# A change to a kernel

A Trainium2 kernel in raw Bass. Each change is traced through the code before it is run; then its result is given, and at the end why.

## The inputs

From the reference program:

~~~python
D_MODEL = 1024
BATCH = 1
SEQ = 256
DEPTH = 2
DEC_BATCH = 8
DEC_SEQ = 4
PAST_LEN = 1024
PAGE_SIZE = 128
HG_HEADS = 4
HG_DIM = 128
HG_WIDTH = HG_HEADS * HG_DIM
SSM_HEADS = 8
SSM_HEAD_DIM = 64
SSM_WIDTH = SSM_HEADS * SSM_HEAD_DIM
SSM_GROUPS = 2
SSM_STATE = 128
SSM_CONV = 4
SSM_CONV_DIM = SSM_WIDTH + 2 * SSM_GROUPS * SSM_STATE
ATT_WINDOWS = (128, 512, 2048)
ATT_DILATIONS = (1, 4, 16)
ATT_N_GROUPS = 3
ATT_HEADS = 4
ATT_HEAD_DIM = 64
ATT_WIDTH = ATT_HEADS * ATT_HEAD_DIM
ATT_KEYS = 128
ATT_BLOCK = 128
ATT_SCALE = ATT_HEAD_DIM ** -0.5
SCAN_CHUNK = 64
OFF_HG = 0
OFF_SSM = OFF_HG + 4 * HG_WIDTH
OFF_ATT = OFF_SSM + SSM_WIDTH + SSM_CONV_DIM + SSM_HEADS
OFF_GATE = OFF_ATT + ATT_N_GROUPS * 3 * ATT_WIDTH
N_IN = OFF_GATE + 3 * D_MODEL
D_FF = 11 * D_MODEL // 4
N_EXPERTS = 8
TOP_K = 2
D_FF_EXPERT = 7 * D_MODEL // 2
N_DENSE = (DEPTH + 1) // 2
N_MOE = DEPTH // 2
EPS = 1e-6
kernel_name = 'hybrid_hgrn2_ssd_dilated_decoder_step'
~~~

The reference program's inputs, by name, type and shape:

~~~text
x_prompt: float32 [1, 256, 1024]
x_sample: float32 [8, 4, 1024]
state_hgrn: float32 [2, 8, 4, 128, 128]
state_ssm: float32 [2, 8, 8, 64, 128]
state_conv: float32 [2, 8, 3, 1024]
cache_kv_w128: float32 [2, 8, 128, 2, 4, 64]
cache_kv_w512: float32 [2, 8, 512, 2, 4, 64]
cache_kv_w2048: float32 [2, 8, 1024, 2, 4, 64]
w_in: float32 [2, 1024, 8968]
mix_norm: float32 [2, 1024]
hgrn_lb_logits: float32 [2, 512]
hgrn_norm: float32 [2, 128]
ssm_conv_w: float32 [2, 4, 1024]
ssm_conv_b: float32 [2, 1024]
ssm_dt_bias: float32 [2, 8]
ssm_a_log: float32 [2, 8]
ssm_d: float32 [2, 8]
ssm_norm: float32 [2, 512]
att_q_norm: float32 [2, 3, 64]
att_k_norm: float32 [2, 3, 64]
w_out_hgrn: float32 [2, 512, 1024]
w_out_ssm: float32 [2, 512, 1024]
w_out_att: float32 [2, 256, 1024]
w_o: float32 [2, 1024, 1024]
ffn_norm: float32 [2, 1024]
w_ffn_up: float32 [1, 1024, 5632]
w_ffn_down: float32 [1, 2816, 1024]
w_router: float32 [1, 1024, 8]
w_moe_up: float32 [1, 8, 1024, 7168]
w_moe_down: float32 [1, 8, 3584, 1024]
~~~

## The kernel

This version passes the check below. Parts that the changes do not touch are left out, as marked.

~~~python
from contextlib import ExitStack
import concourse.bass as bass
from concourse import mybir
F32 = mybir.dt.float32
I32 = mybir.dt.int32
U32 = mybir.dt.uint32
ALU = mybir.AluOpType
ACT = mybir.ActivationFunctionType
AX = mybir.AxisListType
P = 128
D = 1024
KT = D // P
TP, DB, DS = 256, 8, 4
TS = DB * DS
T = TP + TS
DEPTH = 2
# ... lines 17 to 19 left out
TAIL = CONV - 1
NEXP = 8
# ... lines 22 to 32 left out
BLK = [(0, 128), (128, 128), (256, 32)]
LEVELS = [1, 2, 4, 8, 16, 32, 64, 128]
PADW = TAIL + TP
PADT = PADW + DB * (TAIL + DS)
CW = PADT - TAIL
SLAB = 2048
RING = 4
# ... lines 40 to 45 stand in the diff
NS_HG, NS_SSM, NS_AG, NS_OUT, NS_WO = 8, 6, 21, 5, 4
N_PROJ = 2 * (NS_HG + NS_SSM + NS_AG)
# ... lines 48 to 71 left out
def hybrid_decoder(nc, x_prompt, x_sample, state_hgrn, state_ssm, state_conv, cache_kv_w128, cache_kv_w512,
# ... lines 73 to 78 left out
    with ctx:
        def sb(name, shape, dt=F32):
            return ctx.enter_context(nc.sbuf_tensor(name, shape, dt))
        def sem(name):
            return ctx.enter_context(nc.semaphore(name))
        mem = sb("mem", [P, 18816 + 16384 + RING * SLAB])
        arena = mem[:, 0:18816]
        over = mem[:, 18816:18816 + 16384]
        ring = mem[:, 18816 + 16384:18816 + 16384 + RING * SLAB]
        slot = [ring[:, i * SLAB:(i + 1) * SLAB] for i in range(RING)]
        xT = sb("xT", [P, KT, T])
# ... lines 90 to 92 left out
        eslot = [mem[:, MOE0 + i * ESLAB:MOE0 + (i + 1) * ESLAB] for i in range(MRING)]
        def view(base, at, *shape):
            n = 1
            for s in shape:
                n *= s
            v = base[:, at:at + n]
            if len(shape) == 2:
                v = v.rearrange("p (a b) -> p a b", a=shape[0])
            elif len(shape) == 3:
                v = v.rearrange("p (a b c) -> p a b c", a=shape[0], b=shape[1])
            return v
# ... lines 104 to 156 left out
        whole = [view(arena, 4608, 9, 256), view(arena, 6912, 9, 256), view(hflat, 0, 9, 256),
                 view(arena, 11520, 9, 256), view(arena, 13824, 9, 256), view(arena, 16128, 9, 256)]
# ... lines 159 to 165 left out
        pT2 = view(arena, 9216 + 5 * P, 4, P)
        pTn = view(arena, 9216 + 9 * P, AG, P)
# ... lines 168 to 183 stand in the diff
        top = view(arena, 10008, 3, NEXP)
# ... lines 185 to 196 stand in the diff
        rounds = arena[0:1, 10832:10833].bitcast(I32)
        rstd = arena[:, 10836:10836 + T]
        assert 10836 + T <= MOE0
# ... lines 200 to 217 left out
        reset = sb("reset", [P, T])
# ... lines 219 to 225 stand in the diff
        hv = sb("hv", [SH, DEPTH, 3])
        wdt = sb("wdt", [P, KT, SH])
        dskip = sb("dskip", [P, DEPTH, 4])
# ... lines 229 to 232 left out
        bank = [ctx.enter_context(nc.psum_tensor(f"bank{i}", [P, 512], F32)) for i in range(8)]
        signals = {name: sem(name) for name in PER | FFN_PER}
        raised = dict.fromkeys(PER | FFN_PER, 0)
        def at(name, L, k=1):
            return signals[name], L * PER[name] + k
        def at_norm(name, L, which, k=1):
# ... lines 239 to 247 left out
        bank_filled = [sem(f"bank_filled{i}") for i in range(8)]
        bank_drained = [sem(f"bank_drained{i}") for i in range(8)]
        slab_in = [sem(f"slab_in{i}") for i in range(RING)]
        st_out = sem("st_out")
        ident_ready, consts_ready, vecs_in, x_in = map(sem, ("ident_ready", "consts_ready", "vecs_in", "x_in"))
        lb_ready, wdt_in, cstate_in, stored = map(sem, ("lb_ready", "wdt_in", "cstate_in", "stored"))
# ... lines 254 to 262 left out
        jobs, fills = {}, [0] * 8
        def job(key, b):
            assert key not in jobs, key
            jobs[key] = (b, fills[b])
            fills[b] += 1
# ... lines 268 to 400 left out
        for L in range(DEPTH):
            job(("vecs", L), 4)
        for L in range(DEPTH):
            job(("dskip", L), 4)
        for L in range(DEPTH):
            plan_mixer(L)
            if L == 0:
# ... lines 408 to 415 stand in the diff
        def drained(key):
            b, n = jobs[key]
            return bank_drained[b], n + 1
        def psum(key):
            return bank[jobs[key][0]]
# ... lines 421 to 462 left out
        for L in range(DEPTH):
            plan_slabs(L)
        first_slab = [0, NS_MIX + NS_DENSE]
        def slab(n, nr, w):
# ... lines 467 to 485 stand in the diff
            loop_raised[name] += 1
            return loop_signals[name], 1
        def expert(r, e):
            return r * NEXP + e
        def advance(eng, *names):
            for name in names:
                eng.sem_inc(loop_signals[name], LOOP[name])
        eslabs = []
        for part in ("A", "B"):
            steps = [(0, 2), (2, 2), (4, 2), (6, 2)] if part == "A" else [(0, 3), (3, 3), (6, 2)]
# ... lines 496 to 500 left out
        slab_here = [sem(f"slab_here{i}") for i in range(MRING)]
# ... lines 502 to 513 left out
        def _(sp):
# ... lines 515 to 524 left out
            def store(dst, src):
                sp.dma_start(dst, src).then_inc(stored, 16)
                stores[0] += 1
# ... lines 528 to 543 left out
            for L in range(DEPTH):
# ... lines 545 to 621 left out
                for g, dst in enumerate((p_kv128, p_kv512, p_kv2048)):
                    for b in range(2):
                        if g == 0 and b == 0:
                            continue
                        r = dst[L, 0].rearrange("w two h d -> w (two h d)")
                        store(r[(b * P if g else 0):(b * P if g else 0) + P, :], kvtok[:, b, g, :])
# ... lines 628 to 641 stand in the diff
                        if n >= MRING:
# ... lines 643 to 648 stand in the diff
                            w = 4 * (FA if kind[1] == "A" else FB)
# ... lines 650 to 660 stand in the diff
                sp.wait_ge(s0_in[i], 16 * 4 * DEPTH)
                sp.wait_ge(h0_in[i], 16 * 4 * DEPTH)
        @block.gpsimd
        def _(pool):
            count = [0]
            def step(ins):
                count[0] += 1
                ins.then_inc(pool_order, 1)
                pool.wait_ge(pool_order, count[0])
# ... lines 670 to 672 left out
            gp = nc.gpsimd
# ... lines 674 to 724 left out
            for L in range(DEPTH):
# ... lines 726 to 771 left out
                for m in range(KT):
                    for br in range(2):
# ... lines 774 to 779 stand in the diff
            opened = [0] * 8
            n_slab = [0]
            def open_bank(key):
                b, n = jobs[key]
                assert opened[b] == n, key
                opened[b] += 1
                if n > 0:
                    pe.wait_ge(bank_drained[b], n)
                return bank[b]
            def close_bank(ins, key):
                ins.then_inc(bank_filled[jobs[key][0]], 1)
            def put(out, lhsT, rhs, start=True, stop=True):
                return mm(out, lhsT, rhs, start=start, stop=stop, skip_group_check=True)
            def turn(out, in_):
                k, m = in_.shape
                if m == P:
                    return nc.tensor.transpose(out, in_, ident[0:k, 0:k])
                return put(out, in_, ident[0:k, 0:k])
# ... lines 798 to 836 left out
            def token_rows(key, src, blk, tiles, fourfold=True):
                t0, n = BLK[blk]
# ... lines 839 to 1279 left out
            def mixer(L):
# ... lines 1281 to 1333 left out
                        sample_heads(L, pair - 1)
# ... lines 1335 to 1340 stand in the diff
                    w = take_slab(KT, 256)
# ... lines 1342 to 1355 left out
            def router_tile(m):
                if m == 0:
                    pe.wait_ge(w_router_in, 16)
# ... lines 1359 to 1361 left out
                pe.wait_ge(router_x, m + 1)
# ... lines 1363 to 1367 left out
                pe.wait_ge(router_sq, m + 1)
# ... lines 1369 to 1373 left out
                for b, (t0, n) in enumerate(BLK):
                    key = ("htok", b, m // 4)
                    rows = open_bank(key) if m % 4 == 0 else psum(key)
# ... lines 1377 to 1379 left out
            def dense(L):
# ... lines 1381 to 1397 left out
                for m in range(KT):
                    acc = open_bank(("down", L, m))
                    for half in range(2):
                        w = take_slab(h, P)
                        for k in range(h):
                            if m == 0:
                                pe.wait_ge(*drained(("up", L, half * h + k, 1)))
# ... lines 1405 to 1417 left out
            pe.wait_ge(vecs_in, 16 * 14 * DEPTH)
            for L in range(DEPTH):
                acc = open_bank(("vecs", L))
                ins = turn(acc[:, 0:V_N], arena[0:V_N, 3 * D + P * L:3 * D + P * L + P])
                close_bank(ins, ("vecs", L))
            for L in range(DEPTH):
# ... lines 1424 to 1431 stand in the diff
                for c in range(b + 1):
                    rows = P if c < b else n
                    to = ones[0:P, 0:n] if c < b else causal[0:n, 0:n]
                    put(acc[0:n, 8 * b:8 * b + 8], to, chosen[0:rows, c, :], b == 0, False)
# ... lines 1436 to 1481 stand in the diff
                        kind, k0, nk = eslabs[n]
                        f = FA if kind[1] == "A" else FB
                        pe.wait_ge(*eslab_in(it, n))
                        w = eslab_view(n)
                        for i in range(nk):
                            k = k0 + i
                            strips = w[:, i, :].rearrange("p (j q c) -> p q j c", q=4, c=32)
# ... lines 1489 to 1495 stand in the diff
                        pe.wait_ge(*eslab_in(it, n))
                        w = eslab_view(n)
                        for i in range(4):
                            t = 4 * c + i
                            for b in range(TT):
                                for o in range(4):
                                    ins = put(bank[y_bank[b // 2]][32 * o:32 * o + 32, 256 * (b % 2):256 * (b % 2) + 256],
# ... lines 1503 to 1522 stand in the diff
                    for n in range(8, 11):
                        slab_product(n, gate_bank)
# ... lines 1525 to 1563 stand in the diff
            def step(ins):
                count[0] += 1
                ins.then_inc(act_order, 1)
                act.wait_ge(act_order, count[0])
# ... lines 1568 to 1573 left out
            def empty(ins, key):
                ins.then_inc(bank_drained[jobs[key][0]], 1)
                act.wait_ge(*drained(key))
            def fn(out, in_, f, **kw):
                return nc.scalar.activation(out, in_, f, **kw)
            def copy_out(out, key, src):
                act.wait_ge(*filled(key))
                empty(fn(out, src, ACT.Copy), key)
# ... lines 1582 to 1844 left out
            for L in range(DEPTH):
                vr = arena[:, 3 * D + P * L:3 * D + P * L + P]
                rows = [(V_MIX, mix_norm[L].rearrange("(a p) -> a p", p=P)),
# ... lines 1848 to 1866 left out
            for L in range(DEPTH):
# ... lines 1868 to 1871 left out
                empty(fn(vecs[:, L, V_SN:V_N], psum(key)[:, V_SN:V_N], ACT.Copy), key)
            for L in range(DEPTH):
# ... lines 1874 to 1884 stand in the diff
                ins.then_inc(router_sq, 1)
                act.wait_ge(router_sq, m + 1)
                if m == 5:
                    token_copies(0)
            step(fn(t_ln[:, 0:1], eps[:, :], ACT.Ln))
            key = ("sums", 0)
# ... lines 1891 to 1897 stand in the diff
            token_copies(1)
            act.wait_ge(top_apart, 1)
# ... lines 1900 to 1915 stand in the diff
                        ex, f, n = (exA, FA, done_after["gA"]) if part == "A" else (exB, FB, done_after["gB"])
                        act.wait_ge(*lat("m_slab", it, n))
# ... lines 1918 to 1938 stand in the diff
            ve = nc.vector
            def step(ins):
                count[0] += 1
                ins.then_inc(dve_order, 1)
                dve.wait_ge(dve_order, count[0])
# ... lines 1944 to 1946 left out
            def empty(ins, key):
                ins.then_inc(bank_drained[jobs[key][0]], 1)
                dve.wait_ge(*drained(key))
            def tt(out, a, b, op):
                return ve.tensor_tensor(out, a, b, op)
# ... lines 1952 to 1978 left out
            def hgrn_inputs(L):
# ... lines 1980 to 1998 left out
                dst = xpad[:, :, PADW:PADT].rearrange("p m (b c) -> p m b c", b=DB)[:, :, :, 0:TAIL]
# ... lines 2000 to 2279 left out
            def mixer(L):
# ... lines 2281 to 2343 left out
                    sample_heads(L, pair)
# ... lines 2345 to 2352 stand in the diff
                    say(tt(gates[:, m, :], gates[:, m, :], gates[:, 16 + m, :], ALU.add), "mixed_ready", L, m + 1)
                for m in range(KT):
# ... lines 2355 to 2363 left out
                    if L == DEPTH - 1:
                        g = V_FFN + m
                        ins = ve.tensor_scalar(hT[:, m, :], xT[:, m, :], vecs[:, L, g:g + 1], None, ALU.mult)
                        ins.then_inc(router_x, 1)
                        dve.wait_ge(router_x, m + 1)
# ... lines 2369 to 2484 left out
            step(tt(pick, iota[:, 0:NEXP].unsqueeze(1).unsqueeze(1).to_broadcast([P, 3, 2, NEXP]),
                    topf[:, :, 0:2].unsqueeze(3).to_broadcast([P, 3, 2, NEXP]), ALU.is_equal))
# ... lines 2487 to 2557 stand in the diff
                        ex, f, k0 = (exA, FA, 0) if part == "A" else (exB, FB, TT)
                        for b in range(TT):
                            x = ex[:, b, :]
                            dve.wait_ge(*lat("m_exp", it, k0 + b + 1))
                            sigmoid_times(x, x, bank[b][:, 0:f]).then_inc(*lup("m_gated"))
                    def hidden(part):
                        ex, f, k0 = (exA, FA, 0) if part == "A" else (exB, FB, TT)
                        dve.wait_ge(*lat("m_gated", it, k0 + TT))
                        dve.wait_ge(*lat("m_slab", it, done_after["u" + part]))
                        for b in range(TT):
                            halved(ex[:, b, :], ex[:, b, :], bank[3 + b][:, 0:f], ALU.mult).then_inc(*lup("m_hid"))
                        t0 = 0 if part == "A" else 4 * FA // P
                        for b in range(TT):
# ... lines 2571 to 2597 stand in the diff
        'cache_kv_w2048', 'w_in', 'mix_norm', 'hgrn_lb_logits', 'hgrn_norm', 'ssm_conv_w', 'ssm_conv_b',
# ... lines 2599 to 2604 left out
def kernel(**inputs):
# ... lines 2606 to 2611 left out
    for name in _INS:
        a = _np.ascontiguousarray(inputs[name])
        arrays[f"in_{name}_dram"] = a
        args.append(nc.dram_tensor(f"in_{name}_dram", a.shape, _mybir.dt.from_np(a.dtype), kind="ExternalInput").ap())
    for i, shape in enumerate(_OUTS):
        args.append(nc.dram_tensor(f"out_{i}_dram", shape, _mybir.dt.float32, kind="ExternalOutput").ap())
# ... lines 2618 to 2620 left out
~~~

## The check

Each version is built for the chip and then run in the instruction-level simulator with its race detector on. The run must end, and the outputs must be finite and agree with the reference within bounds. A version can fail by a data race, a semaphore race, a deadlock, NaN or inf, wrong values, a read of memory that it has not written, or a refusal by the build. The simulator fills memory that was never written with NaN and refuses most reads of bytes that still belong to an earlier tile.

## Change 1, to the kernel above

~~~diff
--- before.py
+++ after.py
@@ -40,6 +40,7 @@
 ESLAB = 4608
 MRING = 7
 CAP = 96
+OFF_END = 8192.0
 TT = CAP // 32
 FA, FB = 512, 384
 V_MIX, V_FFN, V_CW, V_CB, V_SN, V_HN, V_LB, V_QN, V_KN, V_N = 0, 8, 16, 48, 56, 60, 61, 65, 68, 71
@@ -168,16 +169,17 @@
         om = [view(over, 2304 + 512 * i, 2, 256) for i in range(2)]
         assert 14592 + AG * 4 * P == 16128 and NKEY + AG * P <= 1400
         qsq = yall[:, 4:8, :]
-        yrows = view(arena, 0, 3, D)
-        htok = view(arena, 6912, 3, D)
         xsq = view(arena, 4608, KT, T)
         hidT = view(arena, 0, TT, FE // P, 32)
-        PM_GAP = 10280 - 3456
-        Pm = [view(arena, 3456 + PM_GAP * i, 3, CAP) for i in range(2)]
-        Pm_pair = arena[:, 3456:3456 + 2 * PM_GAP].rearrange("p (e x) -> p e x", e=2)
-        Pc = view(arena, 3744, 3, TT, P)
-        Cm = view(arena, 4896, TT, T)
-        exB = view(arena, 5760, TT, FB)
+        hraw = view(arena, 3456, KT * CAP)
+        htok = view(arena, 6912, 3, D)
+        htokv = view(arena, 6912, 3, 4, KT * 32)
+        xrow = [xT[:, :, :].rearrange("p k t -> p (k t)")[:, D * b:D * b + D] for b in range(2)]
+        xrow.append(view(arena, 5888, D))
+        ylo = [eslot[0][:, 0:D], eslot[0][:, D:2 * D], eslot[1][:, 0:D]]
+        yhi = [eslot[0][:, 2 * D:3 * D], eslot[0][:, 3 * D:4 * D], eslot[1][:, D:2 * D]]
+        exB = view(arena, 4224, TT, FB)
+        assert 4224 + TT * FB <= 5888
         exA = view(hflat, 0, TT, FA)
         yb = view(hflat, TT * FA, TT, 256)
         lg = view(arena, 9984, 3, NEXP)
@@ -185,12 +187,16 @@
         topi = view(arena, 10032, 3, NEXP).bitcast(U32)
         topf = view(arena, 10056, 3, NEXP)
         chosen = view(arena, 10096, 3, NEXP)
-        comb = view(arena, 10120, 3, NEXP)
-        rank = view(arena, 10148, 3, NEXP)
-        rw = view(arena, 10176, 4, 3)
-        t_ln, t_rstd, t_root = (arena[:, 10192 + 4 * i:10195 + 4 * i] for i in range(3))
-        pick = view(arena, 10208, 3, 2, NEXP)
-        spread = view(arena, 10568, 3, NEXP)
+        rw = view(arena, 10120, 4, 3)
+        t_ln, t_rstd = (arena[:, 10132 + 4 * i:10135 + 4 * i] for i in range(2))
+        pick = view(arena, 10140, 3, 2, NEXP)
+        prod = view(arena, 10188, 3, 2, NEXP)
+        two = lambda i: view(arena, 10236 + 6 * i, 3, 2)
+        order2, first_slot, rank2, near, place, weight2, masked = (two(i) for i in range(7))
+        slot_row = two(7).bitcast(I32)
+        hi_7, hi_at = arena[:, 10284:10287], arena[:, 10287:10290]
+        slot_early, slot_late = arena[:, 10290:10293].bitcast(I32), arena[:, 10293:10296].bitcast(I32)
+        lo_a, lo_b = arena[:, 10296:10299], arena[:, 10299:10302]
         route = arena[:, 9984:10592]
         rcount = arena[0:1, 10764:10768]
         wr = view(arena, 10768, KT, NEXP)
@@ -219,7 +225,7 @@
         iota = sb("iota", [P, P])
         steps = sb("steps", [P, 5 * T])
         dts = steps[0:SH, :].rearrange("p (i t) -> p i t", i=5)
-        hg = [view(arena, 2688, KT, CAP), view(steps, 0, KT, CAP)]
+        hg = [view(arena, 2688, TT, KT, 32), view(steps, 0, TT, KT, 32)]
         kb_half = [v[0:64, 5:9, :] for v in whole] + [view(steps[0:64, :], 0, 4, 256), view(over[0:64, :], 1280, 4, 256)]
         vecs = sb("vecs", [P, DEPTH, V_N])
         lb = sb("lb", [P, DEPTH, 2, 4])
@@ -408,8 +414,8 @@
                 plan_dense(L)
         job(("rank", 0), 4)
         for b in range(3):
-            job(("y", b, 0), (0, 2, 0)[b])
-            job(("y", b, 1), (1, 7, 1)[b])
+            for k in range(2):
+                job(("xrow", b, k), ((5, 6), (7, 3), (0, 1))[b][k])
         def filled(key):
             b, n = jobs[key]
             return bank_filled[b], n + 1
@@ -467,19 +473,26 @@
             return slot[n % RING][:, 0:nr * w].rearrange("p (k n) -> p k n", k=nr)
         def tail4(v):
             return v.rearrange("p (b i) -> p b i", i=DS)
-        def load_rounds(eng):
+        xslots = nc.dram_tensor("xslots", (NEXP * CAP, D), F32).ap()
+        yslots = nc.dram_tensor("yslots", (NEXP * CAP, D), F32).ap()
+        def slots_of(v, e):
+            return [v[CAP * e:CAP * e + CAP, 256 * q:256 * q + 256].rearrange("(p b) c -> p b c", b=TT) for q in range(4)]
+        def load_rounds(eng, end):
             eng.wait_ge(rounds_ready, 1)
-            return eng.value_load(rounds, min_val=1, max_val=-(-T // CAP))
+            eng.reg_load(end, rounds)
         block = ctx.enter_context(nc.Block())
-        LOOP = dict(m_pick=1, m_sel=1, m_gathered=2, m_hg=4, m_turned=1, m_weights=TT, m_scattered=8, m_added=8,
-                    m_slab=21, m_exp=2 * TT, m_gated=2 * TT, m_hid=2 * TT, m_hidT=2 * TT, m_y=2)
+        LOOP = dict(m_hgT=1, m_slab=21, m_exp=2 * TT, m_gated=2 * TT, m_hid=2 * TT, m_hidT=2 * TT, m_y=2)
         loop_signals = {name: sem(name) for name in LOOP}
         loop_raised = dict.fromkeys(LOOP, 0)
-        (htok_zeroed, w_router_in, rounds_ready, rank_moved, dve_loop, top_apart, top_exp, chosen_ready, router_x,
-         router_sq, token_rstd) = map(
-            sem, ("htok_zeroed", "w_router_in", "rounds_ready", "rank_moved", "dve_loop", "top_apart", "top_exp",
-                  "chosen_ready", "router_x", "router_sq", "token_rstd"))
-        NDVE = 4 * NEXP + 7
+        (w_router_in, rounds_ready, dve_loop, top_apart, top_exp, chosen_ready, router_x, router_sq, token_rstd) = map(
+            sem, ("w_router_in", "rounds_ready", "dve_loop", "top_apart", "top_exp", "chosen_ready", "router_x",
+                  "router_sq", "token_rstd"))
+        (x_seeded, tok_half0, tok_half1, slots_ready, x_scattered, x_here, y_out, y_added, out_stored) = map(
+            sem, ("x_seeded", "tok_half0", "tok_half1", "slots_ready", "x_scattered", "x_here", "y_out", "y_added",
+                  "out_stored"))
+        lo_here = [sem(f"lo_here{b}") for b in range(3)]
+        hi_here = [sem(f"hi_here{b}") for b in range(3)]
+        NDVE = 9
         def lat(name, it, k):
             return loop_signals[name], (it + 1) * LOOP[name] + k
         def lup(name):
@@ -628,14 +641,17 @@
                 for g, dst in enumerate((s_kv128, s_kv512, s_kv2048)):
                     store(dst[L].rearrange("b i two h d -> (b i) (two h d)"), kvtok[0:TS, 2, g, :])
                 kv_out[L] = stores[0]
+                if L == 0:
+                    for i in range(3):
+                        sp.dma_start(xslots[TP * i:TP * i + TP, :], x_prompt[0]).then_inc(x_seeded, 16)
             weights_until(len(slabs) - 1)
             sp.wait_ge(*filled(("oT", DEPTH - 1)))
             sp.dma_start(wr, w_router[0].rearrange("(k p) e -> p k e", p=P)).then_inc(w_router_in, 16)
             weights_until(len(slabs))
             up_v = w_moe_up[0].rearrange("e (k p) n -> p e k n", p=P)
             down_v = w_moe_down[0].rearrange("e (k p) n -> p e k n", p=P)
-            nr = load_rounds(sp)
-            with sp.Fori(0, nr) as r:
+            end = sp.alloc_register("sp_rounds")
+            with sp.Fori(0, end) as r:
                 for e in range(NEXP):
                     it = expert(r, e)
                     for n, (kind, k0, nk) in enumerate(eslabs):
@@ -643,6 +659,8 @@
                             sp.wait_ge(*eslab_used(it, n - MRING))
                         else:
                             sp.wait_ge(*eslab_used(it - 1, n - MRING + len(eslabs)))
+                        if e == 0 and n == 4:
+                            sp.wait_ge(x_scattered, 96 * (r + 1))
                         if kind == "d":
                             src = down_v[:, e, k0:k0 + nk, :]
                         else:
@@ -650,11 +668,12 @@
                             col0 = (FE if kind[0] == "u" else 0) + (0 if kind[1] == "A" else 4 * FA)
                             src = up_v[:, e, k0:k0 + nk, col0:col0 + w]
                         sp.dma_start(eslab_view(n), src).then_inc(slab_here[n % MRING], 16)
-            for b, (t0, n) in enumerate(BLK):
-                dst = y_prompt[0, t0:t0 + n, :] if t0 < TP else y_sample.rearrange("b i d -> (b i) d")
-                for k in range(2):
-                    sp.wait_ge(*drained(("y", b, k)))
-                store(dst, yrows[0:n, b, :])
+                for b, (t0, n) in enumerate(BLK):
+                    dst = y_prompt[0, t0:t0 + n, :] if t0 < TP else y_sample.rearrange("b i d -> (b i) d")
+                    sp.wait_ge(y_added, 6 * r + 4 + b)
+                    sp.dma_start(dst, xrow[b][0:n, :]).then_inc(out_stored, 16)
+                sp.wait_ge(out_stored, 48 * (r + 1))
+                load_rounds(sp, end)
             sp.wait_ge(stored, 16 * stores[0])
             sp.wait_ge(st_out, 16 * 2 * DEPTH)
             for i in range(2):
@@ -774,6 +793,38 @@
                         pool.wait_ge(*drained(("out", L, br, m)))
                     say(gp.tensor_tensor(gates[:, m, :], gates[:, m, :], gates[:, 8 + m, :], ALU.add),
                         "two_summed", L, m + 1)
+            def put_rows(dst, slots, src):
+                return gp.indirect_dma_start(dst, bass.IndirectOffsetOnAxis(ap=slots, axis=0), src, None,
+                                             bounds_check=last_row, oob_is_err=False)
+            def get_rows(dst, slots, src):
+                return gp.indirect_dma_start(dst, None, src, bass.IndirectOffsetOnAxis(ap=slots, axis=0),
+                                             bounds_check=last_row, oob_is_err=False)
+            pool.wait_ge(token_rstd, 1)
+            pool.wait_ge(tok_half0, 3)
+            for b, (t0, n) in enumerate(BLK):
+                half = htokv[0:n, b, :, 0:P]
+                step(gp.tensor_tensor(half, half, t_rstd[0:n, b:b + 1].unsqueeze(2).to_broadcast([n, 4, P]), ALU.mult))
+            pool.wait_ge(tok_half1, 3)
+            pool.wait_ge(x_seeded, 48)
+            last_row = pool.alloc_register("last_row")
+            pool.reg_mov(last_row, NEXP * CAP - 1)
+            end = pool.alloc_register("pool_rounds")
+            with pool.Fori(0, end) as r:
+                pool.wait_ge(slots_ready, r + 1)
+                for b, (t0, n) in enumerate(BLK):
+                    for k in range(2):
+                        put_rows(xslots, slot_row[0:n, b, k:k + 1], htok[0:n, b, :]).then_inc(x_scattered, 16)
+                load_rounds(pool, end)
+                last = expert(r, NEXP - 1)
+                pool.wait_ge(y_out, 64 * last)
+                for b, (t0, n) in enumerate(BLK):
+                    if b != 1:
+                        pool.wait_ge(*lat("m_slab", last, 15 + b // 2))
+                    get_rows(ylo[b][0:n, :], slot_row[0:n, b, 0:1], yslots).then_inc(lo_here[b], 16)
+                    get_rows(yhi[b][0:n, :], slot_early[0:n, b:b + 1], yslots).then_inc(hi_here[b], 16)
+                pool.wait_ge(y_out, 64 * last + 64)
+                for b, (t0, n) in enumerate(BLK):
+                    get_rows(yhi[b][0:n, :], slot_late[0:n, b:b + 1], yslots).then_inc(hi_here[b], 16)
         @block.tensor
         def _(pe):
             mm = nc.tensor.matmul
@@ -1335,6 +1386,8 @@
                 sample_heads(L, 3)
                 pe.wait_ge(*drained(("att_o", L, 1)))
                 pe.wait_ge(*drained(("oT", L)))
+                if L == DEPTH - 1:
+                    pe.sem_inc(loop_signals["m_slab"], 16)
                 n_slab[0] += 4
                 proj_slab(L, [("out", L, 2, m) for m in range(KT)], 2, yall[:, 8:10, :])
                 for s in range(NS_WO):
@@ -1424,8 +1477,17 @@
                 mixer(L)
                 if L == 0:
                     dense(L)
+            def turn_rows(b):
+                t0, n = BLK[b]
+                for k in range(2):
+                    acc = open_bank(("xrow", b, k))
+                    for i in range(4):
+                        ins = turn(acc[0:n, P * i:P * i + P], xT[:, 4 * k + i, t0:t0 + n])
+                    close_bank(ins, ("xrow", b, k))
             pe.wait_ge(*drained(("wo", 1, KT - 1)))
-            advance(pe, "m_slab")
+            pe.sem_inc(loop_signals["m_slab"], LOOP["m_slab"] - 16)
+            turn_rows(0)
+            turn_rows(1)
             acc = open_bank(("rank", 0))
             pe.wait_ge(chosen_ready, 1)
             for b, (t0, n) in enumerate(BLK):
@@ -1436,46 +1498,15 @@
             for b, (t0, n) in enumerate(BLK):
                 ins = put(acc[0:1, 32:32 + NEXP], ones[0:n, 0:1], chosen[0:n, b, :], False, b == 2)
             close_bank(ins, ("rank", 0))
-            for k in range(6):
-                pe.wait_ge(*drained(("htok", k // 2, k % 2)))
+            turn_rows(2)
+            for b in range(3):
+                for k in range(2):
+                    pe.wait_ge(*drained(("xrow", b, k)))
+            pe.wait_ge(*drained(("htok", 2, 1)))
             pe.wait_ge(*drained(("rank", 0)))
-            advance(pe, "m_gathered", "m_turned", "m_scattered")
             gate_bank, up_bank, y_bank = (0, 1, 2), (3, 4, 5), (6, 7)
-            nr = load_rounds(pe)
-            def gather(it, banks, m0):
-                for i in range(2 * len(banks)):
-                    m = m0 + i
-                    acc = bank[banks[i // 2]][:, 2 * CAP * (i % 2):2 * CAP * (i % 2) + 2 * CAP]
-                    for b in range(3):
-                        ins = put(acc.rearrange("p (e c) -> p e c", e=2), htok[:, b, P * m:P * m + P],
-                                  Pm_pair[:, :, CAP * b:CAP * b + CAP], b == 0, b == 2)
-                    if i % 2:
-                        ins.then_inc(*lup("m_gathered"))
-            def gather_most(it):
-                pe.wait_ge(*lat("m_pick", it, 2))
-                pe.wait_ge(*lat("m_gated", it, 0))
-                gather(it, (0, 1, 2), 0)
-            def gather_rest(it):
-                pe.wait_ge(*lat("m_hg", it, 2))
-                gather(it, (0,), 6)
-            scatter_bank = up_bank + y_bank[0:1]
-            def scatter(it, j):
-                if j == 0:
-                    pe.wait_ge(*lat("m_weights", it, TT))
-                    pe.wait_ge(*lat("m_hid", it, 2 * TT))
-                    pe.wait_ge(*lat("m_y", it, 2))
-                for b in range(TT):
-                    for q in range(4):
-                        if j == 1 and b == 0:
-                            pe.wait_ge(*lat("m_added", it, q + 1))
-                        r = slice(32 * q, 32 * q + 32)
-                        ins = put(bank[scatter_bank[q]][:, 0:T], yb[r, b, P * j:P * j + P], Cm[r, b, :],
-                                  b == 0, b == TT - 1)
-                        if b == TT - 1:
-                            ins.then_inc(*lup("m_scattered"))
-            with pe.Fori(0, nr) as r:
-                gather_most(expert(r, 0))
-                gather_rest(expert(r, 0))
+            end = pe.alloc_register("pe_rounds")
+            with pe.Fori(0, end) as r:
                 for e in range(NEXP):
                     it = expert(r, e)
                     def slab_product(n, out):
@@ -1489,7 +1520,7 @@
                             for b in range(TT):
                                 for q in range(4):
                                     acc = bank[out[b]][32 * q:32 * q + 32, 0:f].rearrange("t (j c) -> t j c", c=32)
-                                    ins = put(acc, hg[e % 2][:, k, 32 * b:32 * b + 32], strips[:, q], k == 0, k == KT - 1)
+                                    ins = put(acc, hg[e % 2][:, b, k, :], strips[:, q], k == 0, k == KT - 1)
                         ins.then_inc(*lup("m_slab"))
                     def slab_down(n):
                         c = eslabs[n][1] // 4
@@ -1503,20 +1534,11 @@
                                               hidT[:, b, t, :], w[:, i, 256 * o:256 * o + 256],
                                               t == 0 and b % 2 == 0, t == 27)
                         ins.then_inc(*lup("m_slab"))
-                    if e % 2 == 0:
-                        pe.wait_ge(*lat("m_hg", it, 8))
+                    pe.wait_ge(*lat("m_hgT", it, 1))
+                    pe.wait_ge(*lat("m_gated", it - 1, 2 * TT))
                     for n in range(4):
                         slab_product(n, gate_bank)
-                        if n < 2 and e > 0:
-                            scatter(it - 1, n)
-                        if n == 2:
-                            pe.wait_ge(*lat("m_sel", it, 1))
-                            for b in range(TT):
-                                pe.wait_ge(*lat("m_added", it - 1, 5 + b))
-                                for tb, (t0, nt) in enumerate(BLK):
-                                    ins = turn(bank[up_bank[b]][:, t0:t0 + nt], Pc[0:nt, tb, b, :])
-                            ins.then_inc(*lup("m_turned"))
-                    pe.wait_ge(*lat("m_weights", it, TT))
+                    pe.wait_ge(*lat("m_hid", it - 1, 2 * TT))
                     for n in range(4, 8):
                         slab_product(n, up_bank)
                     pe.wait_ge(*lat("m_gated", it, TT))
@@ -1525,39 +1547,14 @@
                     pe.wait_ge(*lat("m_hid", it, TT))
                     for n in range(11, 14):
                         slab_product(n, up_bank)
-                    pe.wait_ge(*lat("m_added", it - 1, 8))
+                    pe.wait_ge(*lat("m_y", it - 1, 2))
                     pe.wait_ge(*lat("m_hidT", it, TT))
                     for n in range(14, 21):
                         slab_down(n)
-                        if n == 15 and e % 2 and e < NEXP - 1:
-                            gather_most(it + 1)
-                        if n == 18 and e % 2 and e < NEXP - 1:
-                            gather_rest(it + 1)
                         if n == 17:
                             pe.wait_ge(*lat("m_hidT", it, 2 * TT))
-                last = expert(r, NEXP - 1)
-                scatter(last, 0)
-                scatter(last, 1)
-            def turn_out(b, tiles):
-                t0, n = BLK[b]
-                for m in tiles:
-                    c = P * (m % 4)
-                    ins = turn(psum(("y", b, m // 4))[0:n, c:c + P], xT[:, m, t0:t0 + n])
-                    if m == 3:
-                        close_bank(ins, ("y", b, 0))
-                if tiles[-1] == KT - 1:
-                    close_bank(ins, ("y", b, 1))
-            pe.wait_ge(*lat("m_added", expert(nr - 1, NEXP - 1), 4))
-            for b in range(2):
-                for k in range(2):
-                    open_bank(("y", b, k))
-                turn_out(b, range(0, KT, 2))
-            pe.wait_ge(*lat("m_added", expert(nr - 1, NEXP - 1), 8))
-            for b in range(2):
-                turn_out(b, range(1, KT, 2))
-            for k in range(2):
-                open_bank(("y", 2, k))
-            turn_out(2, range(KT))
+                    if e == 0:
+                        load_rounds(pe, end)
         @block.scalar
         def _(act):
             count = [0]
@@ -1874,11 +1871,21 @@
                 mixer(L)
                 if L == 0:
                     dense(L)
-            act.wait_ge(htok_zeroed, 1)
             def token_copies(half):
                 for b, (t0, n) in enumerate(BLK):
                     key = ("htok", b, half)
-                    copy_out(htok[0:n, b, 512 * half:512 * half + 512], key, psum(key)[0:n, :])
+                    act.wait_ge(*filled(key))
+                    out = htokv[0:n, b, :, P * half:P * half + P].rearrange("t g (k f) -> t k g f", k=4)
+                    src = psum(key)[0:n, :].rearrange("t (k g f) -> t k g f", k=4, g=4)
+                    if half:
+                        ins = fn(out, src, ACT.Copy, scale=t_rstd[0:n, b:b + 1])
+                        ins.then_inc(tok_half1, 1)
+                        act.wait_ge(tok_half1, b + 1)
+                    else:
+                        ins = fn(out, src, ACT.Copy)
+                        ins.then_inc(tok_half0, 1)
+                        act.wait_ge(tok_half0, b + 1)
+                    act.sem_inc(bank_drained[jobs[key][0]], 1)
             for m in range(KT):
                 act.wait_ge(*drained(("wo", 1, m)))
                 ins = fn(xsq[:, m, :], xT[:, m, :], ACT.Square)
@@ -1891,7 +1898,6 @@
             act.wait_ge(*filled(key))
             step(fn(t_ln[:, 0:2], psum(key)[:, 0:2], ACT.Ln, scale=1.0 / D, bias=eps[:, :]))
             empty(fn(t_ln[0:TS, 2:3], psum(key)[0:TS, 2:3], ACT.Ln, scale=1.0 / D, bias=eps[0:TS, :]), key)
-            step(fn(t_root, t_ln, ACT.Exp, scale=0.5))
             ins = fn(t_rstd, t_ln, ACT.Exp, scale=-0.5)
             ins.then_inc(token_rstd, 1)
             act.wait_ge(token_rstd, 1)
@@ -1900,16 +1906,23 @@
             ins = fn(rw[:, 0, :], rw[:, 0, :], ACT.Exp)
             ins.then_inc(top_exp, 1)
             act.wait_ge(top_exp, 1)
-            advance(act, "m_hg", "m_exp", "m_y")
-            nr = load_rounds(act)
-            def gathered_out(it):
-                for i in range(4):
-                    act.wait_ge(*lat("m_gathered", it, i + 1))
-                    src = bank[i % 3][:, 0:4 * CAP].rearrange("p (m e c) -> p m e c", m=2, e=2)
-                    for x in range(2):
-                        fn(hg[x][:, 2 * i:2 * i + 2, :], src[:, :, x, :], ACT.Copy).then_inc(*lup("m_hg"))
-            with act.Fori(0, nr) as r:
-                gathered_out(expert(r, 0))
+            act.wait_ge(*filled(("xrow", 2, 1)))
+            for b, (t0, n) in enumerate(BLK):
+                for k in range(2):
+                    key = ("xrow", b, k)
+                    copy_out(xrow[b][0:n, 512 * k:512 * k + 512], key, psum(key)[0:n, :])
+            advance(act, "m_exp", "m_y")
+            end = act.alloc_register("act_rounds")
+            def load_rows(e):
+                for q, src in enumerate(slots_of(xslots, e)):
+                    act.dma_start(hraw[32 * q:32 * q + 32, :].rearrange("p (b c) -> p b c", b=TT), src).then_inc(x_here, 16)
+            def store_rows(e):
+                for q, dst in enumerate(slots_of(yslots, e)):
+                    act.dma_start(dst, yb[32 * q:32 * q + 32, :, :]).then_inc(y_out, 16)
+            with act.Fori(0, end) as r:
+                act.wait_ge(x_scattered, 96 * (r + 1))
+                act.wait_ge(*lat("m_hgT", expert(r, 0) - 1, 1))
+                load_rows(0)
                 for e in range(NEXP):
                     it = expert(r, e)
                     def gate_exp(part):
@@ -1918,21 +1931,20 @@
                         act.wait_ge(*lat("m_hidT", it - 1, TT if part == "A" else 2 * TT))
                         for b in range(TT):
                             fn(ex[:, b, :], bank[b][:, 0:f], ACT.Tanh, scale=0.5).then_inc(*lup("m_exp"))
-                    act.wait_ge(*lat("m_turned", it, 1))
-                    for b in range(TT):
-                        fn(Cm[:, b, :], bank[3 + b][:, 0:T], ACT.Copy).then_inc(*lup("m_weights"))
+                    if e < NEXP - 1:
+                        act.wait_ge(*lat("m_hgT", it, 1))
+                        load_rows(e + 1)
                     gate_exp("A")
                     gate_exp("B")
-                    if e % 2 and e < NEXP - 1:
-                        gathered_out(it + 1)
-                    act.wait_ge(*lat("m_scattered", it - 1, 8))
+                    if e == 0:
+                        load_rounds(act, end)
                     act.wait_ge(*lat("m_slab", it, done_after["d"]))
                     yf = yb.rearrange("p b n -> p (b n)")
                     fn(yf[:, 0:512], bank[6][:, :], ACT.Copy).then_inc(*lup("m_y"))
                     fn(yf[:, 512:768], bank[7][:, 0:256], ACT.Copy).then_inc(*lup("m_y"))
-            for b, (t0, n) in enumerate(BLK):
-                key = ("y", b, 0)
-                copy_out(yrows[0:n, b, 0:512], key, psum(key)[0:n, :])
+                    act.wait_ge(*lat("m_y", it, 2))
+                    store_rows(e)
+                    act.wait_ge(y_out, 64 * it + 64)
         @block.vector
         def _(dve):
             count = [0]
@@ -2345,8 +2357,6 @@
                 sample_output(L)
                 if L == DEPTH - 1:
                     step(ve.memset(route, 0.0))
-                    ve.memset(htok[:, 2, :], 0.0).then_inc(htok_zeroed, 1)
-                    dve.wait_ge(htok_zeroed, 1)
                 for m in range(KT):
                     gated(2, m)
                     dve.wait_ge(*at("two_summed", L, m + 1))
@@ -2487,71 +2497,73 @@
             ins = tt(chosen, pick[:, :, 0, :], pick[:, :, 1, :], ALU.add)
             ins.then_inc(chosen_ready, 1)
             dve.wait_ge(chosen_ready, 1)
+            step(tt(order2[:, :, 0], topf[:, :, 0], topf[:, :, 1], ALU.min))
+            step(tt(order2[:, :, 1], topf[:, :, 0], topf[:, :, 1], ALU.max))
+            step(tt(pick, iota[:, 0:NEXP].unsqueeze(1).unsqueeze(1).to_broadcast([P, 3, 2, NEXP]),
+                    order2.unsqueeze(3).to_broadcast([P, 3, 2, NEXP]), ALU.is_equal))
+            step(ve.tensor_scalar(first_slot, order2, float(CAP), OFF_END - 1, ALU.mult, ALU.add))
+            step(ve.tensor_scalar(hi_7, order2[:, :, 1], float(NEXP - 1), OFF_END, ALU.is_equal, ALU.mult))
             e1, den, p1, p2 = (rw[:, i, :] for i in range(4))
             step(tt(e1, top[:, :, 1], top[:, :, 0], ALU.subtract))
             dve.wait_ge(token_rstd, 1)
             ins = tt(e1, e1, t_rstd, ALU.mult)
             ins.then_inc(top_apart, 1)
             dve.wait_ge(top_apart, 1)
-            for i in range(2):
-                step(ve.memset(Pm[i][:, 2, :], 0.0))
+            def to_slots(step, done):
+                step(ve.tensor_scalar(near, rank2, 1.0, None, ALU.is_ge))
+                step(ve.scalar_tensor_tensor(near, rank2, float(CAP), near, ALU.is_le, ALU.mult))
+                step(tt(place, rank2, first_slot, ALU.add))
+                step(ve.scalar_tensor_tensor(slot_row, near, -OFF_END, place, ALU.mult, ALU.add))
+                step(tt(hi_at, place[:, :, 1], hi_7, ALU.add))
+                step(ve.scalar_tensor_tensor(slot_early, near[:, :, 1], -OFF_END, hi_at, ALU.mult, ALU.add))
+                step(ve.scalar_tensor_tensor(hi_at, place[:, :, 1], OFF_END, hi_7, ALU.add, ALU.subtract))
+                ins = ve.scalar_tensor_tensor(slot_late, near[:, :, 1], -OFF_END, hi_at, ALU.mult, ALU.add)
+                ins.then_inc(slots_ready, 1)
+                dve.wait_ge(slots_ready, done)
             key = ("rank", 0)
             dve.wait_ge(*filled(key))
-            step(tt(rank[:, 0:2, :], psum(key)[:, 0:16].rearrange("p (b e) -> p b e", b=2), chosen[:, 0:2, :], ALU.mult))
-            step(tt(rank[0:TS, 2, :], psum(key)[0:TS, 16:24], chosen[0:TS, 2, :], ALU.mult))
+            step(tt(prod[:, 0:2], psum(key)[:, 0:16].rearrange("p (b e) -> p b e", b=2).unsqueeze(2)
+                    .to_broadcast([P, 2, 2, NEXP]), pick[:, 0:2], ALU.mult))
+            step(tt(prod[0:TS, 2], psum(key)[0:TS, 16:24].unsqueeze(1).to_broadcast([TS, 2, NEXP]), pick[0:TS, 2], ALU.mult))
+            step(ve.tensor_reduce(rank2, prod, AX.X, ALU.add))
+            to_slots(step, 1)
             empty(ve.tensor_reduce(rcount[:, 0:1], psum(key)[0:1, 32:32 + NEXP], AX.X, ALU.max), key)
             step(ve.tensor_scalar(rcount[:, 1:2], rcount[:, 0:1], float(CAP), 1.0, ALU.is_gt, ALU.add))
             step(ve.scalar_tensor_tensor(rcount[:, 2:3], rcount[:, 0:1], 2.0 * CAP, rcount[:, 1:2], ALU.is_gt, ALU.add))
             ins = ve.tensor_copy(rounds, rcount[:, 2:3])
             ins.then_inc(rounds_ready, 1)
             dve.wait_ge(rounds_ready, 1)
-            advance(dve, "m_pick", "m_sel", "m_weights", "m_gated", "m_hid", "m_hidT", "m_added")
-            nr = load_rounds(dve)
-            def add_scattered(it):
-                for j in range(2):
-                    for q in range(4):
-                        m = 2 * q + j
-                        dve.wait_ge(*lat("m_scattered", it, 4 * j + q + 1))
-                        tt(xT[:, m, :], xT[:, m, :], bank[3 + q][:, 0:T], ALU.add).then_inc(*lup("m_added"))
-            with dve.Fori(0, nr) as r:
+            dve.wait_ge(top_exp, 1)
+            step(ve.tensor_scalar(den, e1, 1.0, None, ALU.add))
+            step(ve.reciprocal(p1, den))
+            step(tt(p2, p1, e1, ALU.mult))
+            step(tt(lo_a, topf[:, :, 0], topf[:, :, 1], ALU.is_lt))
+            step(tt(lo_b, topf[:, :, 0], topf[:, :, 1], ALU.is_gt))
+            step(tt(e1, lo_a, p1, ALU.mult))
+            step(tt(den, lo_b, p2, ALU.mult))
+            step(tt(weight2[:, :, 0], e1, den, ALU.add))
+            step(tt(e1, lo_b, p1, ALU.mult))
+            step(tt(den, lo_a, p2, ALU.mult))
+            step(tt(weight2[:, :, 1], e1, den, ALU.add))
+            for b in range(3):
+                dve.wait_ge(*drained(("xrow", b, 1)))
+            advance(dve, "m_hgT", "m_gated", "m_hid", "m_hidT")
+            end = dve.alloc_register("dve_rounds")
+            def add_expert(r, b, k, rows):
+                n = BLK[b][1]
+                ve.scalar_tensor_tensor(xrow[b][0:n, :], rows[b][0:n, :], masked[0:n, b, k:k + 1], xrow[b][0:n, :],
+                                        ALU.mult, ALU.add).then_inc(y_added, 1)
+            with dve.Fori(0, end) as r:
                 order = [0]
                 def lstep(ins):
                     order[0] += 1
                     ins.then_inc(dve_loop, 1)
                     dve.wait_ge(dve_loop, r * NDVE + order[0])
-                def weights():
-                    dve.wait_ge(top_exp, 1)
-                    lstep(ve.tensor_scalar(den, e1, 1.0, None, ALU.add))
-                    lstep(ve.reciprocal(den, den))
-                    lstep(tt(p1, den, t_root, ALU.mult))
-                    lstep(tt(p2, p1, e1, ALU.mult))
-                    lstep(tt(comb, pick[:, :, 0, :], p1.unsqueeze(2).to_broadcast([P, 3, NEXP]), ALU.mult))
-                    lstep(tt(spread, pick[:, :, 1, :], p2.unsqueeze(2).to_broadcast([P, 3, NEXP]), ALU.mult))
-                    lstep(tt(comb, comb, spread, ALU.add))
-                def pick_slots(it, e):
-                    for b, (t0, n) in enumerate(BLK):
-                        ins = ve.tensor_scalar(Pm[e % 2][0:n, b, :], iota[0:n, 1:CAP + 1], rank[0:n, b, e:e + 1],
-                                               t_rstd[0:n, b:b + 1], ALU.is_equal, ALU.mult)
-                        if b < 2:
-                            lstep(ins)
-                    ins.then_inc(*lup("m_pick"))
-                    dve.wait_ge(*lat("m_pick", it, 1))
-                def pick_pair(it, e):
-                    dve.wait_ge(*lat("m_gathered", it - 1, 2))
-                    pick_slots(it, e)
-                    pick_slots(it + 1, e + 1)
-                def weigh_slots(it, e):
-                    dve.wait_ge(*lat("m_turned", it - 1, 1))
-                    for b, (t0, n) in enumerate(BLK):
-                        ins = ve.tensor_scalar(Pc[0:n, b, :, :].rearrange("p b (q t) -> p b q t", q=4),
-                                               Pm[e % 2][0:n, b, :].rearrange("p (b t) -> p b t", b=TT).unsqueeze(2)
-                                               .to_broadcast([n, TT, 4, 32]), comb[0:n, b, e:e + 1], None, ALU.mult)
-                        if b < 2:
-                            lstep(ins)
-                    ins.then_inc(*lup("m_sel"))
-                pick_pair(expert(r, 0), 0)
-                weights()
-                weigh_slots(expert(r, 0), 0)
+                def turn_expert(it, e):
+                    dve.wait_ge(x_here, 64 * (it + 1))
+                    ve.transpose(hg[e % 2].rearrange("p b k t -> p (b k t)"), hraw).then_inc(*lup("m_hgT"))
+                turn_expert(expert(r, 0), 0)
+                lstep(tt(masked, weight2, near, ALU.mult))
                 for e in range(NEXP):
                     it = expert(r, e)
                     def gate(part):
@@ -2571,27 +2583,24 @@
                             dve.wait_ge(*lat("m_hid", it, k0 + b + 1))
                             ve.transpose(hidT[:, b, t0:t0 + f // 32, :].rearrange("p j t -> p (j t)"), ex[:, b, :]
                                          ).then_inc(*lup("m_hidT"))
-                    if e > 0:
-                        add_scattered(it - 1)
                     gate("A")
-                    if e % 2 and e < NEXP - 1:
-                        pick_pair(it + 1, e + 1)
                     if e < NEXP - 1:
-                        weigh_slots(it + 1, e + 1)
+                        turn_expert(it + 1, e + 1)
                     hidden("A")
                     gate("B")
                     hidden("B")
+                    if e == 0:
+                        load_rounds(dve, end)
+                for b in range(3):
+                    dve.wait_ge(lo_here[b], 16 * (r + 1))
+                    add_expert(r, b, 0, ylo)
+                for b in range(3):
+                    dve.wait_ge(hi_here[b], 32 * (r + 1))
+                    dve.wait_ge(y_added, 6 * r + b + 1)
+                    add_expert(r, b, 1, yhi)
+                lstep(ve.tensor_scalar(rank2, rank2, float(-CAP), None, ALU.add))
+                to_slots(lstep, r + 2)
                 assert order[0] == NDVE, order
-                add_scattered(expert(r, NEXP - 1))
-                dve.wait_ge(*lat("m_sel", expert(r, NEXP - 1), 1))
-                for b, (t0, n) in enumerate(BLK):
-                    ve.tensor_scalar(rank[0:n, b, :], rank[0:n, b, :], float(-CAP), None, ALU.add
-                                     ).then_inc(rank_moved, 1)
-                dve.wait_ge(rank_moved, r * 3 + 3)
-            for b, (t0, n) in enumerate(BLK):
-                key = ("y", b, 1)
-                dve.wait_ge(*filled(key))
-                empty(ve.tensor_copy(yrows[0:n, b, 512:1024], psum(key)[0:n, :]), key)
         assert raised == {k: DEPTH * v for k, v in PER.items()} | FFN_PER, raised
         assert loop_raised == {k: NEXP * v for k, v in LOOP.items()}, loop_raised
 _INS = ['x_prompt', 'x_sample', 'state_hgrn', 'state_ssm', 'state_conv', 'cache_kv_w128', 'cache_kv_w512',
~~~

### Trace

1. The diff in order.
 - Constants: `OFF_END = 8192.0`.
 - Views: `Pm`, `Pc`, `Cm` and `yrows` go. `hraw`, `htokv`, `xrow` (two on `xT`, one at arena 5888), `ylo`/`yhi` in `eslot[0..1]` and slot tables in `route` come; `exB` moves and `hg` takes a new layout.
 - PSUM: `("y",b,k)` jobs become `("xrow",b,k)` on banks 5,6 / 7,3 / 0,1.
 - DRAM: `xslots`, `yslots`, 768 rows of 1024.
 - Loop counts: LOOP shrinks, `NDVE = 9`, `end` registers replace `value_load`.
 - SP: seeds `xslots`, stores outputs per round.
 - Pool: scales half 0, scatters, gathers.
 - PE: early `m_slab` +16, `turn_rows`, no gather/scatter matmuls.
 - ACT: token copies, `xrow` copies, row loads and stores.
 - DVE: slot arithmetic, block transposes, weighted adds.

2. Space. `hidT` ends at 3·28·32 = 2688, `hg[0]` at 3456, `hraw` at 4224, `exB` at 5376, `xrow[2]` spans 5888–6912, `htok` 6912–9984. In `route`: `rw` 10120–10132, `t_rstd` to 10139, `pick` to 10188, `prod` to 10236, `two(7)` to 10284, `lo_b` to 10302. No overlap.

3. Does `xrow[0]`/`xrow[1]` overwrite `xT` while it is still read? ACT writes only after `act.wait_ge(*filled(("xrow", 2, 1)))`, the last PE read. The Trainium skill's TensorE page says matmuls complete in program order, so all earlier turns are done. DVE's read for `hT` precedes `router_x`, which PE passed; ACT's own squares raised `router_sq`. Ordered.

4. Slot values. `first_slot = 96e + 8191`, `place = rank + 96e + 8191`. With rank 1..96, `near` = 1 and slot = 96e + rank − 1, within 0..767. Otherwise the value stays near 8191 or above; rank 0−96 gives at least 8095, above 767, so skipped. `slot_early` adds 8192 for expert 7; `slot_late` is place + 8192 − hi_7 − 8192·near, in range only for expert 7 and near. Every live second pick lands once; the lower pick can never be expert 7. Values are exact in fp32.

5. Rows beyond TS in block 2: `route` is memset to 0.0 and `prod[0:TS, 2]` writes only live rows, so `rank2` reads zeros. `t_ln` rows there are zero too. Nothing unwritten enters.

6. Layout. ACT writes `htokv` as g, k, f: position 256g + 32k + f holds feature 128k + 32g + f. `slots_of` gives partition 32q+p, block b, from row 96e+3p+b, columns 256q onward. A 32×32 transpose puts `hg[32q+f, b, k, p]`, feature 128k+32q+f, as `w[:, i, :]` expects. `yb` partition 32o+t, block b, returns to row 96e+3t+b, column 256o. Consistent both ways.

7. Scaling. Half 1 takes `scale=t_rstd` in ACT; half 0 is copied plain, then Pool multiplies by `t_rstd` after `token_rstd` and `tok_half0 >= 3`. The old `t_root` cancelled the factor in `Pm`; with it gone `weight2` is the bare probability. Right.

8. The removed `htok_zeroed` wait: ACT's first `htok` write follows `drained(("wo",1,5))`, which DVE raises after the old memset point. Rows 32+ of block 2 are no longer read, since every use is `[0:n]`.

9. Are unwritten DRAM rows read? `xslots` is seeded by 3 × 256 rows = 768, and Pool waits `x_seeded` 48 before scattering. `yslots` is fully stored for experts 0..6 before `y_out >= 64*last`, and expert 7 before 64·last+64.

10. Skipped gather rows leave old weights in `ylo`/`yhi`. The columns reach 4096 of slot 0 and 2048 of slot 1, each filled by a down slab of 4·1024; finite, times `masked` = 0. No NaN. Slots 0 and 1 last hold slabs 14 and 15, and Pool waits `m_slab` 15 and 16.

11. Early and late gathers write `yhi[b]` with no wait on `hi_here[b]` between. Is this a race? The row sets are disjoint by step 4: a row in range in one is out of range in the other. Likewise the early gather touches no expert-7 row while ACT may store it. DVE waits `hi_here >= 32`, the full total of both, as the DMA page requires. Bytes do not conflict; only a detector that widens to the whole view would object, which the printed lines do not settle.

12. Next round: SP refills slot 0 only after `out_stored >= 48*(r+1)`, itself after `y_added` 6r+4..6r+6, so the adds are done. DVE rewrites slots after all gathers arrived; scatter reads finished through `x_here`. ACT waits `y_out` 64·it+64 before reusing `yb`.

13. Loop counts. Before the loop `m_hgT` = 1; expert 0 raises it to 2 = lat(0,1). ACT's `lat(-1,1)` = 1. `m_gated` and `m_hid` start at 6, `m_y` at 2, matching lat(−1, ·). `m_slab` 16+5 = 21. lsteps: 1 masked + 1 rank + 7 in `to_slots` = 9. `x_scattered` 6·16 = 96. No stuck wait.

14. `hg` reuse: `turn_expert(it+1)` follows gate("A") of `it`, whose `m_exp` required PE past `it-1`. `hraw` reuse waits `m_hgT`. Bank reuse: gate by `m_gated`, up by `m_hid`, y by `m_y`; entry waits drain every `xrow`, `htok(2,1)` and rank.

15. The early +16 admits thresholds 15 and 16 only, slots 0 and 1. With MRING·ESLAB = 32256 against 43392 that is about columns 11136–20352. Are mixer operands still live there? PE waits `drained(("att_o", L, 1))` and `drained(("oT", L))` first; the locations of `yall`, `gates` and the late DVE reads are in left-out lines, so this cannot be decided.

16. `Fori(0, end)` enters with `end` unset; each engine loads it in the body. This fits a loop tested at its end; the count is at least 1, so a first trip is always due. The Trainium skill does not say how the builder tests it.

17. Weighing: the arithmetic, layouts and counts all close. The riskiest access is the early weight load into slots 0–1, closed as far as printed by the `oT` and `att_o` waits; next are the two gathers into `yhi`, closed by disjoint rows and `hi_here` 32. No printed line fails, so the forecast is a pass, with a race the likeliest alternative.

Verdict before the run: it passes the check (chance of passing: 66 in 100).

### Result

The version failed with a data race.

~~~text
RaceCondition: Single-core race (core 0)
WRITE(mem) without proper synchronization with prior op WRITE(mem) that updates hi_here0 to 16, but this WRITE only waited on hi_here0 >= 0. Both are SDMA packets (numbered per (queue, engine) ring, over the whole run, in the order their producers registered them): prior is packets on SWDGE queue 0 (qPoolDynamic) engines 0,1,2,3,4,5,6,7,8,9,10,11,12,13,14,15 (#7 on engine 0); current is packets on SWDGE queue 0 (qPoolDynamic) engines 0,1,2,3,4,5,6,7,8,9,10,11,12,13,14,15 (#12 on engine 0): same ring (engine 0), but no packet from #7 up to (not including) #12 carries DMB or WB, and a bit on the [cut]
Prior Instruction I-1754 :  PL DMACopy out=[dt.float32@mem_set+13184:[[43392, 128], [1, 1024]]] in=[dt.float32@yslots_set:[[1024, 768], [1, 1024]], dt.int32@mem_set+10290:[[43392, 128], [1, 1]], R[Pool_last_row]] queue=qPoolDynamic mode=Copy oob_is_err=False cce_op=AluOpType.bypass single_packet=False ant_dge_precooked=False  update:S[hi_here0]+=16
Current Instruction I-1765 :  PL DMACopy wait:S[y_out]>=R[Pool_tmp_1762] out=[dt.float32@mem_set+13184:[[43392, 128], [1, 1024]]] in=[dt.float32@yslots_set:[[1024, 768], [1, 1024]], dt.int32@mem_set+10293:[[43392, 128], [1, 1]], R[Pool_last_row]] queue=qPoolDynamic mode=Copy oob_is_err=False cce_op=AluOpType.bypass single_packet=False ant_dge_precooked=False  update:S[hi_here0]+=16
~~~

## Trying a fix

Step 11 names this pair and step 17 wrongly closes it: I-1754 and I-1765 both write `yhi[0]` at `mem_set+13184`, and the later one waited on `hi_here0 >= 0`. Pool must wait for the early gather's full 16 per block; the DVE's 32 comes too late.

~~~diff
--- before.py
+++ after.py
@@ -825,4 +825,5 @@
                 pool.wait_ge(y_out, 64 * last + 64)
                 for b, (t0, n) in enumerate(BLK):
+                    pool.wait_ge(hi_here[b], 32 * r + 16)
                     get_rows(yhi[b][0:n, :], slot_late[0:n, b:b + 1], yslots).then_inc(hi_here[b], 16)
         @block.tensor
~~~

Each round raises `hi_here[b]` by 16 twice, so `32 * r + 16` means that the early gather has landed, and the late increment can only follow this wait. The same line covers all three blocks. No cycle arises, since the early gather needs nothing issued after it. The remaining risk is a fault behind this one, in the weighted adds, the output stores or the values; the traced counts and layouts there close, so a pass is likelier. Chance of passing: 82 in 100.

The patched version passed the check.

The run confirms that a wait on `hi_here[b]` between the early and late gathers ends the reported race, and no further fault showed. It does not show which bytes a skipped row touches, and the patched version was not run on a chip. The wait is real ordering and cures the fault as the check states it. It gives up the overlap of a block's early gather with its late one; the rest of the change stays.

## Why change 1 failed

A write to bytes that an earlier DMA writes must be ordered after that DMA's completion. The message reports that this order is missing, and the Trainium skill's DMA page agrees that a shared queue does not order two DMAs. Before the change the expert outputs did not pass through indirect gathers: DVE added each expert's output from PSUM, ordered by `m_scattered` and `m_added`.

By the code the live rows are disjoint. If out-of-range rows write nothing, a chip would not be harmed and only the checker objects (not run).

The trace in hindsight. Step 11 found the very pair and asked the right question, then left it open: "Bytes do not conflict; only a detector that widens to the whole view would object, which the printed lines do not settle". Step 17 then counted it as "closed by disjoint rows and `hi_here` 32", which was the false step. Assumed unchecked: that the checker sees which destination rows an out-of-range index skips. The printed `get_rows` passes the same `yhi[b][0:n, :]` twice, and DVE's `hi_here` 32 orders the reader, not the two writers. That was enough to rank a race first.

Step 9 has a similar gap. The early gather names all of `yslots`, including expert 7's 96 rows, which may still be unwritten in the first round; only the run-time slots avoid them. Neither run objects to that, and the patched version keeps it.

Step 4's "at least 8095" is also wrong for later rounds: with three rounds the third uses ranks down to −192, giving 7999. It still exceeds 767, so the conclusion holds.

To carry over. Where two indirect gathers write one destination view and only run-time indices keep their rows apart, look for a wait on the first one's completion semaphore before the second; disjoint rows may spare the bytes, but here the checker objected all the same. The message prints the whole declared output and does not say whether it counted the skipped rows as written. This does not extend to every indirect DMA: the six `put_rows` scatters into `xslots` have no wait between them in the failing version or the patched one, and the patched one passed.
